# A change to a kernel

A Trainium2 kernel in Tile. Each change is traced through the code before it is run; then its result is given, and at the end why.

## The inputs

From the reference program:

~~~python
D_MODEL = 1024
BATCH = 1
SEQ = 256
DEPTH = 2
N_MIXERS = 2
N_RET_LAYERS = (DEPTH + 1) // 2
N_MLA_LAYERS = DEPTH // 2
ROPE_BASE = 10000.0
NORM_EPS = 1e-6
RET_HEADS = 4
RET_QK_DIM = D_MODEL // RET_HEADS
RET_V_DIM = 2 * RET_QK_DIM
RET_WIDTH = RET_HEADS * RET_V_DIM
RET_CHUNK = 128
MLA_HEADS = 16
MLA_NOPE = 128
MLA_ROPE = 64
MLA_V = 128
Q_LORA = 3 * D_MODEL // 4
KV_LORA = D_MODEL // 4
MLA_WIDTH = MLA_HEADS * MLA_V
Q_BLOCK = 128
PLE_DIM = 256
DEPTH_2 = 1
CONV_CH = D_MODEL // 2
CONV_K = 31
CONV_GROUPS = 8
POOL_CH = D_MODEL // 2
POOL_WINDOWS = (2, 4, 8, 16)
N_POOL_GROUPS = len(POOL_WINDOWS)
POOL_GROUP_CH = POOL_CH // N_POOL_GROUPS
POOL_GROUP_OUT = D_MODEL // N_POOL_GROUPS
N_BRANCH = 2
COL_A_VAL = CONV_CH
COL_A_GATE = 2 * CONV_CH
COL_POOL = 2 * CONV_CH + POOL_CH
COL_GATE_A = COL_POOL + D_MODEL
IN_COLS = COL_POOL + N_BRANCH * D_MODEL
D_FF = ((8 * D_MODEL // 3 + 127) // 128) * 128
FFN_K = 3
ALPHA = (2.0 * DEPTH_2) ** 0.25
LN_EPS = 1e-5
def setup_inputs(seed=0):
    out = dict(first_inputs(seed))
    for name, value in second_inputs(seed + 1).items():
        if name != "x":
            out[name + "_2"] = value
    return out
def setup_inputs(seed=0):
    import zlib
    import numpy as np
    out = dict(_drawn_inputs(seed))
    spreads = {}
    factors = {'post_norm_g': 2.781,
     'ret_gn_g': 3.234,
     'mla_q_norm_g': 5.723,
     'mla_kv_norm_g': 3.746,
     'b_ada_2': 8.0,
     'w_dw_a_2': 3.903,
     'b_dw_a_2': 8.0,
     'ln_a_g_2': 35.102,
     'ln_a_b_2': 64.0,
     'w_pw_a_2': 3.651,
     'pool_scale_2': 64.0,
     'ln1_b_2': 2.856,
     'b_dw_f_2': 27.409,
     'ln2_b_2': 2.832}
    for name, (base, spread) in spreads.items():
        noise = np.random.default_rng([zlib.crc32(name.encode()), seed]).standard_normal(out[name].shape)
        drawn = base * np.exp(spread * noise) if base else spread * noise
        out[name] = __import__('jax').numpy.asarray(drawn.astype(out[name].dtype))
    for name, factor in factors.items():
        out[name] = (out[name] * factor).astype(out[name].dtype)
    return out
~~~

## The kernel

This version passes the check below. Parts that the changes do not touch are left out, as marked.

~~~python
import math
from contextlib import ExitStack
import numpy as np
import concourse.bass as bass
import concourse.tile as tile
from concourse import mybir
from concourse._compat import with_exitstack
from concourse.masks import make_identity
F32 = mybir.dt.float32
F32R = mybir.dt.float32r
I32 = mybir.dt.int32
AF = mybir.ActivationFunctionType
ALU = mybir.AluOpType
ADD, SUB, MUL = ALU.add, ALU.subtract, ALU.mult
AX = mybir.AxisListType
P = 128
S = 256
D = 1024
DB = D // P
RMS_EPS = 1e-6
LN_EPS = 1e-5
ALPHA = 2.0 ** 0.25
NEG = -3.0e38
D_FF = 2816
FB = D_FF // P
NG = 258
VECS = [
# ... lines 28 to 32 left out
VOFF = {}
# ... lines 34 to 37 left out
NV = _o
CSTS = [("dmask", 4 * 384), ("causal", 256), ("rec", 64)]
COFF = {}
# ... lines 41 to 44 left out
NC = _o
def frequencies():
    f = np.empty((P, 2), np.float32)
    for c, half in ((0, 128), (1, 32)):
        e = np.arange(half, dtype=np.float32) / np.float32(half)
        f[:, c] = np.tile(10000.0 ** (-e.astype(np.float64)), P // half)
    return f
def constants():
# ... lines 53 to 64 left out
    cst[:, o + P:o + S] = np.where(k <= q, 0.0, NEG)
    o = COFF["rec"]
    for g, w in enumerate((2, 4, 8, 16)):
        cst[:, o + 16 * g:o + 16 * g + 16] = 1.0 / np.minimum(np.arange(16) + 1, w)
    return cst.astype(np.float32)
@with_exitstack
def tile_kernel(ctx, tc, order, xT, pT, pos, vec, cst, cv, rows, wada, wts, outT):
    nc = tc.nc
    V, A, T, G = nc.vector, nc.scalar, nc.tensor, nc.gpsimd
    cp = ctx.enter_context(tc.tile_pool(name="cp", bufs=1))
    hp_ = ctx.enter_context(tc.tile_pool(name="half", bufs=14))
    wp = ctx.enter_context(tc.tile_pool(name="wp", bufs=5))
    tp = ctx.enter_context(tc.tile_pool(name="tp", bufs=8))
    sp = ctx.enter_context(tc.tile_pool(name="sp", bufs=8))
    pp = ctx.enter_context(tc.tile_pool(name="pp", bufs=8, space=bass.MemoryType.PSUM))
    dp = ctx.enter_context(tc.tile_pool(name="dp", bufs=1, space=bass.MemoryType.DRAM))
    uid = [0]
    def nm(s):
        uid[0] += 1
        return f"{s}_{uid[0]}"
    def bank():
        return pp.tile([P, 512], F32, tag="bank", name=nm("ps"))
    def bank2():
        return bank().rearrange("p (b t) -> p b t", b=2)
    class Blk:
        def __init__(self, nb, dt=F32):
            self.t = [hp_.tile([P, 4, S], dt, tag="half", name=nm("half")) for _ in range((nb + 3) // 4)]
        def __getitem__(self, k):
            return self.t[k // 4][:, k % 4, :]
        def span(self, k, n):
            return self.t[k // 4][:, k % 4:k % 4 + n, :]
        def pair(self, i):
            return self.span(2 * i, 2)
    class Wide(Blk):
        def __init__(self, extra):
            self.t = [hp_.tile([P, 4, S + extra], F32, tag="half", name=nm("half")) for _ in range(2)]
    def two(nb):
        return Blk(nb, F32R), Blk(nb, F32R)
    def vtiles():
        return (hp_.tile([P, 2, 512], F32R, tag="half", name=nm("half")),
                hp_.tile([P, 512], F32, tag="half", name=nm("half")))
    def t2(dt=F32):
        return tp.tile([P, 2, S], dt, tag="t2", name=nm("t2"), bufs=6)
    def t1(dt=F32, tag="t1", bufs=8):
        return tp.tile([P, S], dt, tag=tag, name=nm("t1"), bufs=bufs)
    def small(n):
        return sp.tile([P, n], F32, tag="small", name=nm("sm"), bufs=8)
    class Seq:
        def __init__(self, entries, width=P, parts=True, ready=(), by=None):
            self.e, self.w, self.i, self.parts, self.ready, self.by = entries, width, 0, parts, list(ready), by
        def next(self):
            per = D // self.w
            s = self.i % per
            if s == 0:
                self.h, self.l = load(self.e[self.i:self.i + per], self.w, self.parts, self.ready.pop(0) if self.ready else None, self.by)
            self.i += 1
            sl = slice(s * self.w, (s + 1) * self.w)
            return self.h[:, sl], self.l[:, sl]
    def fetch(entries, width, parts=True, step=D, pinned=False):
        g = len(order)
        order.append((width, list(entries)))
        n = len(entries) * width
        tag, bufs = (("raw", 6), ("wh", 5), ("wl", 5))[0 if parts else [0, 1][g % len([0, 1])]]
        raw = wp.tile([P, D], F32, tag=tag, name=nm("raw"), bufs=bufs)
        for o in range(0, n, step):
            e = min(n, o + step)
            d = nc.sync.dma_start(out=raw[:, o:e], in_=wts[g, :, o:e])
            if pinned:
                tc.keep_in_program_order(d)
        return raw[:, :n]
    def load(entries, width, parts=True, raw=None, by=None):
        if raw is None:
            raw = fetch(entries, width, parts)
        if not parts:
            return raw, raw
        n = raw.shape[1]
        hi = wp.tile([P, D], F32R, tag="wh", name=nm("wh"), bufs=5)[:, :n]
        lo = wp.tile([P, D], F32R, tag="wl", name=nm("wl"), bufs=5)[:, :n]
# ... lines 143 to 145 left out
        else:
            A.copy(hi, raw)
        second.tensor_sub(lo, raw, hi.bitcast(F32))
        return hi, lo
    def nouter(name, ms, kbs, c0=0):
        return [(name, kb * P, c0 + m * P) for m in ms for kb in kbs]
    def split(hi, lo, src, scale=None):
        if scale is None:
            A.copy(hi, src)
            V.tensor_sub(lo, src, hi.bitcast(F32))
        else:
            A.activation(hi, src, AF.Copy, scale=scale)
            V.scalar_tensor_tensor(lo, src, scale, hi.bitcast(F32), MUL, SUB)
    clk = [0.0]
    queue = []
    busy = [False]
    def after(us, fn):
        queue.append((clk[0] + us, fn))
        queue.sort(key=lambda e: e[0])
    mods = {"rate": None, "last": 0.0, "n": 0}
    def mod_rate(us):
        mods["rate"], mods["last"] = us, clk[0]
    def tick(us):
        clk[0] += us
        if busy[0]:
            return
        busy[0] = True
        if mods["rate"] and clk[0] - mods["last"] >= mods["rate"] and mods["n"] < 41:
            mods["last"] = clk[0]
            ada()
        while queue and queue[0][0] <= clk[0]:
            queue.pop(0)[1]()
        busy[0] = False
    def drain():
        busy[0] = True
        while queue:
            due, fn = queue.pop(0)
            clk[0] = max(clk[0], due)
            fn()
        busy[0] = False
    def cols(r):
        return math.prod(r.shape[1:])
    def mm(ps, l, r, first, last):
        T.matmul(ps, l[0], r[0], start=first, stop=False)
        T.matmul(ps, l[0], r[1], start=False, stop=False)
        T.matmul(ps, l[1], r[0], start=False, stop=last)
        tick(3 * cols(r[0]) / 2400.0)
    def mm32(ps, w, r, first, last):
        T.matmul(ps, w, r, start=first, stop=last)
        tick(4 * r.shape[-1] / 2400.0)
    def rhs(pair, kb):
        return pair[0][kb], pair[1][kb]
    xt = Blk(DB)
    vc = cp.tile([P, NV], F32, name="vec")
    posi = tp.tile([P, S], I32, tag="t1", name="posi", bufs=8)
    cs = cp.tile([P, NC], F32, name="cst")
    def load_x(q):
        tc.keep_in_program_order(nc.sync.dma_start(out=xt.pair(q), in_=xT[:, 2 * q:2 * q + 2, :]))
    v0 = [("ret_in", kb * P, 2048) for kb in range(8)]
    tc.keep_in_program_order(nc.sync.dma_start(out=vc, in_=vec))
    load_x(0)
    v0raw = []
    for q in range(3):
        v0raw.append(fetch(v0[2 * q:2 * q + 2], 512, q >= 1, 512 if q == 0 else D, True))
        if q < 2:
            load_x(q + 1)
        if q == 1:
            load_x(3)
    tc.keep_in_program_order(nc.sync.dma_start(out=posi, in_=pos.partition_broadcast(P)))
    ident = cp.tile([P, P], F32, name="ident")
    make_identity(nc, ident)
    ones = cp.tile([P, P], F32, name="ones")
    V.memset(ones, 1.0)
    wu = bank()
    for _ in range(9):
        T.matmul(wu[:, :P], ones, ones, start=True, stop=True)
    eps_r = cp.tile([P, 1], F32, name="eps_r")
    V.memset(eps_r, RMS_EPS)
    eps_l = cp.tile([P, 1], F32, name="eps_l")
    V.memset(eps_l, LN_EPS)
    eps_a = cp.tile([P, 1], F32, name="eps_a")
    V.memset(eps_a, LN_EPS / ALPHA ** 2)
    A.copy(cp.tile([P, 1], F32, name="first"), eps_l)
    def col(name, i, n=1):
        o = VOFF[name] + i
        return vc[:, o:o + n]
    def cc(name, o, n):
        return cs[:, COFF[name] + o:COFF[name] + o + n]
    def sum_pairs(pairs, fold=False):
        tot = None
        for i, p in enumerate(pairs):
            sq = t2()
            A.activation(sq, p, AF.Square)
            if tot is None:
                tot = sq
            elif fold or i < len(pairs) - 1:
                V.tensor_add(tot, tot, sq)
        if fold:
            V.tensor_add(tot[:, 0, :], tot[:, 0, :], tot[:, 1, :])
            return [tot[:, 0:1, :]]
        return [tot, sq] if len(pairs) > 1 else [tot]
    def warm(x):
        A.activation(small(1), x, AF.Abs_reciprocal_sqrt, bias=eps_r)
    class Sums:
        def __init__(self, both, fold):
            self.both, self.fold, self.tot, self.own, self.ps = both, fold, None, False, None
        def feed(self, x):
            sq = t2()
            A.activation(sq, x, AF.Square)
            if self.tot is None:
                self.tot = [sq, x]
                return
            V.tensor_add(self.tot[0], self.tot[0], sq)
            if self.both:
                new = self.tot[1] if self.own else t2()
                V.tensor_add(new, self.tot[1], x)
                self.tot[1], self.own = new, True
        def put(self, pieces, first, last):
            for ps, p in zip(self.ps, pieces):
                n = p.shape[1]
                for b in range(n):
                    T.matmul(ps, ones, p[:, b, :], start=first and b == 0, stop=last and b == n - 1)
        def flush(self):
            if self.ps is not None:
                return
            self.ps = [bank()[:, :S] for _ in range(2 if self.both else 1)]
            warm(self.tot[0][:, 0, 0:1])
            for i, t in enumerate(self.tot if self.fold else []):
                if i == 0 or self.own:
                    V.tensor_add(t[:, 0, :], t[:, 0, :], t[:, 1, :])
                    self.tot[i] = t[:, 0:1, :]
            self.put(self.tot, True, False)
        def end(self, x, last):
            self.flush()
            sq = t2()[:, :x.shape[1], :]
            A.activation(sq, x, AF.Square)
            self.put([sq, x], False, last)
    def sum_mm(ps, pairs):
        bs = [p[:, b, :] for p in pairs for b in range(p.shape[1])]
        for k, x in enumerate(bs):
            T.matmul(ps, ones, x, start=(k == 0), stop=(k == len(bs) - 1))
    def newton(r0, ve, out, eps=None):
        t = t1()
        V.tensor_mul(t, r0, r0)
        u = t1()
        if eps is None:
            V.tensor_mul(u, ve, t)
        else:
            V.scalar_tensor_tensor(u, ve, eps, t, ADD, MUL)
        V.scalar_tensor_tensor(out, u, 3.0, r0, SUB, MUL)
        return out
    def rms_neg2(ps, n, out=None):
        ve = t1()
        V.tensor_scalar(ve, ps, 1.0 / n, RMS_EPS, MUL, ADD)
        r0 = t1()
        A.activation(r0, ps, AF.Abs_reciprocal_sqrt, bias=eps_r, scale=1.0 / n)
        return newton(r0, ve, t1(tag="nr", bufs=3) if out is None else out)
    def ln_stats(ps, n, eps=(eps_l, LN_EPS)):
        mu = t1(tag="mu", bufs=2)
        A.activation(mu, ps[0], AF.Copy, scale=1.0 / n)
        msq = t1()
        A.activation(msq, ps[0], AF.Square, scale=1.0 / n)
        var = t1()
        V.scalar_tensor_tensor(var, ps[1], 1.0 / n, msq, MUL, SUB)
        r0 = t1()
        A.activation(r0, var, AF.Abs_reciprocal_sqrt, bias=eps[0])
        return mu, newton(r0, var, t1(tag="nr", bufs=3), eps=eps[1])
    def bc2(t, n=2):
        return t.unsqueeze(1).to_broadcast([P, n, S])
    mod = cp.tile([P, 48], F32, name="mod")
    sc = cp.tile([P, D], F32, name="siluc")
    def ada_steps():
        def fetch(n):
            ch = sp.tile([P, D], F32, tag="ada1", name=nm("adach"), bufs=2)
            tc.keep_in_program_order(nc.sync.dma_start(out=ch, in_=wada[n * P:(n + 1) * P, :]))
            return ch
        have = [fetch(0), fetch(1)]
# ... lines 323 to 333 left out
    def every(us, n, step):
        def run():
            step()
            if n > 1:
                every(us, n - 1, step)
        after(us, run)
    def ada():
        mods["n"] += 1
        next(ada_it, None)
# ... lines 343 to 347 left out
    MAGIC = 1.5 * 2.0 ** 23
    def trig(fcol, cos_out, sin_out):
# ... lines 350 to 352 left out
        V.tensor_scalar(n, ang, 1.0 / two_pi, MAGIC, MUL, ADD)
        V.tensor_scalar(n, n, MAGIC, None, SUB)
        r = t1()
        V.scalar_tensor_tensor(r, n, -C1, ang, MUL, ADD)
# ... lines 357 to 362 left out
        q = t1()
        V.scalar_tensor_tensor(q, r, math.pi / 2, w, ADD, SUB)
        V.tensor_scalar(q, q, math.pi, -math.pi, ALU.min, ALU.max)
        A.activation(cos_out, q, AF.Sin)
    cosT = cp.tile([P, S], F32, name="cosT")
    sinT = cp.tile([P, S], F32, name="sinT")
    cos4 = cp.tile([P, S], F32, name="cos4")
    sin4 = cp.tile([P, S], F32, name="sin4")
    def prenorm(x, layer, then):
        pair = two(DB)
        for b in range(DB):
            split(pair[0][b], pair[1][b], x[b], col("pre_norm_g", layer * 8 + b))
        def squares():
            sq = sum_pairs([x.pair(b) for b in range(4)], layer == 1)
            after(3.9 if layer else 1.64, lambda: stats(sq))
        def stats(sq):
            ps = bank()[:, :S]
            sum_mm(ps, sq)
            then(rms_neg2(ps, D))
        after(3.33, squares)
        return pair
    rot = tp.tile([P, 2, S], F32, tag="rot", name="rot", bufs=2)
    cosR, sinR = rot[:, 0, :], rot[:, 1, :]
    rc = cp.tile([P, 2], F32, name="rc")
    cosT = t2()
    r0 = {}
    def have_r0(nr):
        r0["nr"] = nr
        for b in range(2):
            dg = t1()
            V.scalar_tensor_tensor(dg[:, :P], ident, -0.5, nr[:, b * P:(b + 1) * P], MUL, MUL, accum_out=rc[:, b:b + 1])
        V.scalar_tensor_tensor(cosR, cosT[:, 0, :], -0.5, nr, MUL, MUL)
        V.scalar_tensor_tensor(sinR, cosT[:, 1, :], -0.5, nr, MUL, MUL)
# ... lines 396 to 398 left out
    xp = prenorm(xt, 0, have_r0)
    after(3.72, lambda: trig(col("freq", 0), cosT[:, 0, :], cosT[:, 1, :]))
    after(21.4, lambda: tc.keep_in_program_order(nc.sync.dma_start(out=cs, in_=cst)))
    def trig4():
        trig(col("freq", 1), cos4, sin4)
        for q in (0, 2):
            V.tensor_scalar(sin4[32 * q:32 * q + 32, :], sin4[32 * q:32 * q + 32, :], -1.0, None, MUL)
    def silu_c():
        tc.keep_in_program_order(nc.sync.dma_start(out=sc, in_=cv.partition_broadcast(P)))
        A.activation(sc, sc, AF.Silu)
    after(12.0, silu_c)
    after(18.0, ada)
    after(30.0, lambda: mod_rate(10))
    after(40.0, trig4)
    ret_g = two(16)
    rs = [dict() for _ in range(4)]
    def ret_v(h):
# ... lines 416 to 426 left out
        v0, v1 = rs[h]["v"] = vtiles()
        split(v0[:, 0, :], v0[:, 1, :], psv[0], rc[:, 0:1])
        A.activation(v1, psv[1], AF.Copy, scale=rc[:, 1:2])
    def ret_gate(h):
        sg = rs[h]["sg"] = Blk(4)
        seq = Seq(nouter("ret_in", range(32 + 4 * h, 36 + 4 * h), range(8)))
        for hf in range(2):
            ps = bank2()
            for b in range(2):
                for kb in range(8):
                    mm(ps[:, b, :], seq.next(), rhs(xp, kb), kb == 0, kb == 7)
            gr = t2()
            V.scalar_tensor_tensor(gr, ps, -0.5, bc2(r0["nr"]), MUL, MUL)
            A.activation(sg.pair(hf), gr, AF.Silu)
    def ret_qk(h):
        for t in range(2):
# ... lines 443 to 452 left out
            if t == 0:
                parts = t2(F32R), t2(F32R)
                split(*parts, r)
            else:
                kp = t2(F32R)
                parts = [kp[:, i, :].rearrange("p (b t) -> p b t", b=2) for i in range(2)]
                split(*parts, r[:, :, :P])
            rs[h][t] = *parts, r
    def ret_scores(h):
# ... lines 462 to 467 left out
        am = tp.tile([P, 384], F32, tag="am", name=nm("am"), bufs=2)
        V.tensor_mul(am, psa[:, :384], cc("dmask", h * 384, 384))
        ah = tp.tile([P, S], F32R, tag="ah", name=nm("ah"), bufs=2)
        al = tp.tile([P, S], F32R, tag="al", name=nm("al"), bufs=2)
        split(ah, al, am[:, :S])
        rs[h]["a"] = ah, al, am[:, S:]
    def ret_av(h):
# ... lines 475 to 478 left out
        for hf in range(2):
            ps = bank2()
            for b in range(2):
                vs = slice((2 * hf + b) * P, (2 * hf + b + 1) * P)
                mm(ps[:, b, :], (v0[:, 0, vs], v0[:, 1, vs]), (ah, al), True, False)
                mm32(ps[:, b, P:], v1[:, vs], a1, False, True)
            pss.append(ps)
        sq = sum_pairs(pss, True)
        for m in range(4):
            V.scalar_tensor_tensor(sg[m], pss[m // 2][:, m % 2, :], col("ret_gn_g", 4 * h + m), sg[m], MUL, MUL)
        def gn():
            pst = bank()[:, :S]
            sum_mm(pst, sq)
            nrg = rms_neg2(pst, 512)
            for hf in range(2):
                sl = sg.pair(hf)
                V.scalar_tensor_tensor(sl, sl, -0.5, bc2(nrg), MUL, MUL)
                split(ret_g[0].pair(2 * h + hf), ret_g[1].pair(2 * h + hf), sl)
        after(7.0, gn)
    for h in range(4):
        ret_v(h)
        ret_qk(h)
        after(7.0, lambda h=h: ret_scores(h))
        ret_gate(h)
        after(2.04, lambda h=h: ret_av(h))
    def out_proj(name, pairs, ka, rate, done, layer):
        ys = proj_banks()
        mod_rate(rate)
        seq = Seq(nouter(name, range(8), range(ka)) + nouter(name, range(8), range(ka, 16)))
        for m in range(8):
            for kb in range(ka):
                mm(ys.at(m), seq.next(), rhs(pairs, kb), ys.starts(m) and kb == 0, False)
        drain()
        mod_rate(None)
        prep = ple_proj(layer)
        for m in range(8):
            for kb in range(ka, 16):
                mm(ys.at(m), seq.next(), rhs(pairs, kb), False, kb == 15 and ys.ends(m))
            if ys.ends(m):
                done(m, ys)
        return ys, prep
    class proj_banks:
        def __init__(self):
            self.b = [bank2() for _ in range(5)]
        def starts(self, m):
            return m % 2 == 0 or m == 7
        def at(self, m):
            return self.b[m // 2][:, m % 2, :] if m < 7 else self.b[4][:, 0, :]
        def ends(self, m):
            return m % 2 == 1 or m == 6
        def piece(self, m):
            return self.b[m // 2] if m < 6 else self.b[m - 3][:, 0:1, :]
    def proj_sums(both, get, key):
        sums = Sums(both, 0)
        def done(m, ys):
            x = get(m, ys)
            if m < 6:
                sums.feed(x)
                if m == 5:
                    after({"r": 2.0, "m": 0.96}[key], sums.flush)
            elif m == 6:
                after({"r": 1.28, "m": 1.06}[key], lambda: sums.end(x, False))
            else:
                drain()
                sums.end(x, True)
        return sums, done
    pgh = cp.tile([P, 16], F32, name="pgh")
    V.tensor_scalar(pgh, col("post_norm_g", 0, 16), -0.5, None, MUL)
    def post(x, ys, sums, layer, prepared, seen=None):
        x1 = Blk(DB)
        def scaled(ks):
            for k in ks:
                A.activation(x1[k], ys.at(k), AF.Copy, scale=pgh[:, layer * 8 + k:layer * 8 + k + 1])
        scaled(range(3))
        nry = rms_neg2(sums.ps[0], D)
        scaled(range(3, DB))
        prj = prepared()
        x1p = two(DB)
        for k, n in ((0, 1), (1, 1), (2, 2), (4, 2), (6, 1), (7, 1)):
            V.tensor_mul(x1.span(k, n), x1.span(k, n), bc2(nry, n))
            V.tensor_add(x1.span(k, n), x1.span(k, n), x.span(k, n))
            split(x1p[0].span(k, n), x1p[1].span(k, n), x1.span(k, n))
        x2 = Blk(DB)
        def fin(ps, k, n):
            sgm = t2()[:, :n, :]
            A.activation(sgm, ps, AF.Sigmoid)
            V.tensor_mul(sgm, sgm, prj.span(k, n))
            V.tensor_add(x2.span(k, n), sgm, x1.span(k, n))
            if seen:
                seen(x2.span(k, n), k)
        half_outer(f"ple_gate{layer}", x1p, fin)
        return x2
    def half_outer(name, xpair, fin, nk=8):
        seq = Seq([(name, kb * P, m * P) for kb in range(nk) for m in range(4)] + nouter(name, range(4, 8), range(nk)))
        ps = [bank2() for _ in range(2)]
# ... lines 574 to 584 left out
    def ple_proj(layer):
        php = [tp.tile([P, 2, S], F32R, tag="fa", name=nm("php"), bufs=3) for _ in range(2)]
        raw = t2()
        nc.gpsimd.dma_start(out=raw, in_=pT[:, 2 * layer:2 * layer + 2, :])
        split(php[0], php[1], raw)
        def prepared():
            seq = Seq(nouter(f"ple_proj{layer}", range(8), range(2)))
            tiles = [seq.next() for _ in range(16)]
            prj = Blk(DB)
            for i in range(4):
                ps = bank2()
                for b in range(2):
                    for kb in range(2):
                        mm(ps[:, b, :], tiles[(2 * i + b) * 2 + kb], (php[0][:, kb, :], php[1][:, kb, :]), kb == 0, kb == 1)
                A.copy(prj.pair(i), ps)
            return prj
        return prepared
    sums, done = proj_sums(False, lambda m, ys: ys.piece(m), "r")
    ys, prep = out_proj("ret_out", ret_g, 12, 1.8, done, 0)
    xt = post(xt, ys, sums, 0, prep)
    gq = cp.tile([P, 8], F32, name="gq")
    V.tensor_scalar(gq[:, :6], col("mla_q_norm_g", 0, 6), 0.25 * 192.0 ** -0.5, None, MUL)
    V.tensor_scalar(gq[:, 6:], col("mla_kv_norm_g", 0, 2), 0.25, None, MUL)
    nr2 = cp.tile([P, S], F32, name="nr2")
    krs = t1(tag="krs", bufs=1)
    kr = [tp.tile([P, 2, S], F32R, tag="rot", name=nm("kr"), bufs=2) for _ in range(2)]
    def rope4(src, put):
        sw = t1()
        for q in range(4):
            A.copy(sw[32 * q:32 * q + 32, :], src[32 * (q ^ 1):32 * (q ^ 1) + 32, :])
        a = t1()
        V.tensor_mul(a, src, cos4)
        V.tensor_mul(sw, sw, sin4)
        V.tensor_add(a, a, sw)
        put(a)
    def put_kr(a):
        for e in range(2):
            own, other = slice(64 * e, 64 * e + 64), slice(64 - 64 * e, 128 - 64 * e)
            for part in kr:
                nc.gpsimd.memset(part[other, e, :].bitcast(F32), 0.0)
            split(kr[0][own, e, :], kr[1][own, e, :], a[own])
    r1 = {}
    def have_r1(nr):
        r1["nr"] = nr
        V.tensor_mul(nr2, nr, nr)
    lat = two(8)
    def lora(banks, sq, n, first):
# ... lines 632 to 637 left out
        A.activation(rs0, v, AF.Abs_reciprocal_sqrt, bias=eps_r)
# ... lines 639 to 641 left out
        for i in range(nt):
            cr = t1()
            V.scalar_tensor_tensor(cr, banks[i // 2][:, i % 2, :], gq[:, first + i:first + i + 1], rr, MUL, MUL)
            split(lat[0][first + i], lat[1][first + i], cr)
    pskr = bank()[:, :S]
    pskv = bank2()
# ... lines 648 to 654 left out
    rope4(krs, put_kr)
    sqkv = sum_pairs([pskv], True)
    after(3.5, lambda: lora([pskv], sqkv, 256, 6))
    cqb = []
    seq = Seq(nouter("mla_in", range(6), range(8)))
    for i in range(3):
        ps = bank2()
# ... lines 662 to 664 left out
        cqb.append(ps)
    cqs = sum_pairs(cqb, True)
    after(4.0, lambda: lora(cqb, cqs, 768, 0))
    sgs = {}
    seq_g = Seq(nouter("mla_in", range(16), range(8), 1088))
    def mla_gate(p):
        if p % 2 == 0:
            sgs[p // 2] = Blk(4)
        ps = bank2()
        for b in range(2):
            for kb in range(8):
                mm(ps[:, b, :], seq_g.next(), rhs(xp, kb), kb == 0, kb == 7)
        gr = t2()
        V.scalar_tensor_tensor(gr, ps, -0.5, bc2(r1["nr"]), MUL, MUL)
        A.activation(sgs[p // 2].pair(p % 2), gr, AF.Silu)
    mla_g = two(16)
    causal = cc("causal", 0, 256)
    def lat_rhs(kb, first=0):
        return lat[0][first + kb], lat[1][first + kb]
# ... lines 684 to 687 left out
    def mla_proj(p):
        st = hd[p]
        psr = bank()[:, :S]
        for kb in range(6):
            mm(psr, seq_q.next(), lat_rhs(kb), kb == 0, kb == 5)
        qr = st["qr"] = (t1(F32R, "qrh", 2), t1(F32R, "qrl", 2))
        rope4(psr, lambda a: split(qr[0], qr[1], a))
        psq = bank2()
        for b in range(2):
            for kb in range(6):
                mm(psq[:, b, :], seq_q.next(), lat_rhs(kb), kb == 0, kb == 5)
        qk0 = st["qk0"] = t2().rearrange("p x (b t) -> p x b t", b=2)
        qp = t2(F32R).rearrange("p x (b t) -> p x b t", b=2)
        qn = st["qn"] = [qp[:, i] for i in range(2)]
        split(*qn, psq[:, :, P:])
        A.copy(qk0[:, 0], psq[:, :, :P])
        psk = bank2()
        for b in range(2):
            for kb in range(2):
                mm(psk[:, b, :], seq_k.next(), lat_rhs(kb, 6), kb == 0, kb == 1)
        kn = st["kn"] = (t2(F32R), t2(F32R))
        split(kn[0], kn[1], psk)
        A.copy(qk0[:, 1], psk[:, :, :P])
        psv = bank2()
        ws = [seq_v.next() for _ in range(2)]
        for b in range(2):
            bs = slice(b * P, (b + 1) * P)
            for kb in range(2):
                c = lat_rhs(kb, 6)
                mm(psv[:, b, :], (c[0][:, bs], c[1][:, bs]), ws[kb], kb == 0, kb == 1)
        v = st["v"] = t2(F32R), t1()
        split(v[0][:, 0, :], v[0][:, 1, :], psv[:, 0, :])
        A.copy(v[1], psv[:, 1, :])
    def mla_scores(p):
        st = hd[p]
        qn, kn, qr, qk0 = st["qn"], st["kn"], st["qr"], st["qk0"]
        st["p"] = []
        ps0 = bank()[:, :S].rearrange("p (e t) -> p e t", e=2)
        mm(ps0, (qr[0][:, :P], qr[1][:, :P]), (kr[0][:, :, :P], kr[1][:, :, :P]), True, False)
        ps1 = bank2()
        mm(ps1, (qr[0][:, P:], qr[1][:, P:]), kr, True, False)
        for e in range(2):
            mm32(ps0[:, e, :], qk0[:, 0, e, :], qk0[:, 1, e, :], False, e == 1)
        for e in range(2):
            mm(ps1[:, e, :], (qn[0][:, e, :], qn[1][:, e, :]), (kn[0][:, e, :], kn[1][:, e, :]), False, e == 1)
        for e in range(2):
            sm = tp.tile([P, 384], F32, tag="am", name=nm("sm"), bufs=2)
            mx = small(2)
            V.tensor_tensor_reduce(sm[:, :P], ps0[:, e, :], causal[:, P:], 1.0, NEG, ADD, ALU.max, mx[:, 0:1])
            V.tensor_tensor_reduce(sm[:, P:], ps1[:, e, :], causal, 1.0, NEG, ADD, ALU.max, mx[:, 1:2])
            ngm = small(2)
            V.tensor_scalar(ngm, mx, -1.0, None, MUL)
            ssum = small(2)
            A.activation(sm[:, :P], sm[:, :P], AF.Exp, bias=ngm[:, 0:1], accum_out=ssum[:, 0:1])
            A.activation(sm[:, P:], sm[:, P:], AF.Exp, bias=ngm[:, 1:2], accum_out=ssum[:, 1:2])
            rin = small(2)
            V.reciprocal(rin, ssum)
            for i, part in enumerate((sm[:, :P], sm[:, P:])):
                if 0 >> (2 * (p > 3) + i) & 1:
                    A.activation(part, part, AF.Copy, scale=rin[:, i:i + 1])
                else:
                    V.tensor_scalar(part, part, rin[:, i:i + 1], None, MUL)
            st["p"].append(sm)
        after(8.8, lambda: mla_turn(p))
    def mla_turn(p):
        st = hd[p]
        st["a"] = []
        for e in range(2):
            sm = st["p"][e]
            pst = bank()
            for i in range(3):
                T.transpose(pst[:, i * P:(i + 1) * P], sm[:, i * P:(i + 1) * P], ident)
            ah = tp.tile([P, S], F32R, tag="ah", name=nm("ah"), bufs=2)
            al = tp.tile([P, S], F32R, tag="al", name=nm("al"), bufs=2)
            split(ah, al, pst[:, :S])
            a1 = tp.tile([P, P], F32, tag="a1", name=nm("a1"), bufs=2)
            A.copy(a1, pst[:, S:384])
            st["a"].append((ah, al, a1))
        after(3.2, lambda: mla_av(p))
    def mla_av(p):
        st = hd[p]
        v0, v1 = st["v"]
        pso = bank2()
        for e in range(2):
            ah, al, a1 = st["a"][e]
            vs = slice(e * P, (e + 1) * P)
            mm(pso[:, e, :], (v0[:, 0, vs], v0[:, 1, vs]), (ah, al), True, False)
            mm32(pso[:, e, P:], v1[:, vs], a1, False, True)
        gt = t2()
        V.tensor_mul(gt, pso, sgs[p // 2].pair(p % 2))
        split(mla_g[0].pair(p), mla_g[1].pair(p), gt)
    mod_rate(7.61)
    ng = 0
    for p in range(8):
        while ng < [3, 4, 6, 8, 8, 8, 8, 8][p]:
            mla_gate(ng)
            ng += 1
        if p == 4:
            mod_rate(12.84)
        mla_proj(p)
        after(3.07, lambda p=p: mla_scores(p))
    sums, done = proj_sums(False, lambda m, ys: ys.piece(m), "m")
    ys, prep = out_proj("mla_out", mla_g, 12, 2.27, done, 1)
    sumt = Sums(True, 1)
    st = {}
    def seen(x, k):
        if k < 6:
            sumt.feed(x)
            if k == 4:
                after(4.16, sumt.flush)
        elif k == 6:
            after(2.2, lambda: sumt.end(x, False))
        else:
            after(2.3, lambda: stats_in(x))
    def stats_in(x):
        sumt.end(x, True)
        st["in"] = ln_stats(sumt.ps[::-1], D)
    xt = post(xt, ys, sums, 1, prep, seen)
    while mods["n"] < 41:
        ada()
    s1 = cp.tile([P, 16], F32, name="s1")
    ms = cp.tile([P, 16], F32, name="ms")
    def mod_scales(w):
        sl = slice(8 * w, 8 * w + 8)
        V.tensor_scalar(s1[:, sl], mod[:, 8 + 24 * w:16 + 24 * w], 1.0, None, ADD)
        V.tensor_scalar(ms[:, sl], s1[:, sl], -0.5, None, MUL)
    lng = cp.tile([P, 20], F32, name="lng")
    for i, n, c in ((0, "ln1_g_2", 8), (16, "ln_a_g_2", 4)):
        V.tensor_scalar(lng[:, i:i + c], col(n, 0, c), -0.5, None, MUL)
    def modulate(x, which, mu, nrl, pairs, pair, raw=None):
        shift = mod[:, 24 * which:24 * which + 8]
        for i in pairs:
            t = t2()
            V.tensor_sub(t, x.pair(i), bc2(mu))
            V.tensor_mul(t, t, bc2(nrl))
            for b in range(2):
                k = 2 * i + b
                m1 = ms[:, 8 * which + k:8 * which + k + 1]
                A.activation(pair[0][k], t[:, b, :], AF.Identity, bias=shift[:, k:k + 1], scale=m1)
                if raw is None:
                    full = t[:, b, :]
                    V.tensor_scalar(full, t[:, b, :], m1, shift[:, k:k + 1], MUL, ADD)
                else:
                    full = raw[k]
                    A.activation(full, t[:, b, :], AF.Identity, bias=shift[:, k:k + 1], scale=m1)
                V.tensor_sub(pair[1][k], full, pair[0][k].bitcast(F32))
    def ahead(extra):
        w = Wide(len(extra))
        for c, src in enumerate(extra):
            for h in range(2):
                A.copy(w.t[h][:, :, S + c], src[:, 4 * h:4 * h + 4])
        return w
    def ahead_mm(name, tiles, w, n, k_outer=4):
        first, rest = tiles[:k_outer], tiles[k_outer:]
        seq = Seq([(name, kb * P, m * P) for kb in range(8) for m in first] + nouter(name, rest, range(8)), parts=False)
        banks = [bank()[:, :S + n] for _ in first]
        for kb in range(8):
            for b in banks:
                mm32(b, seq.next()[0], w[kb], kb == 0, kb == 7)
        for _ in rest:
            banks.append(bank()[:, :S + n])
            for kb in range(8):
                mm32(banks[-1], seq.next()[0], w[kb], kb == 0, kb == 7)
        return banks
    def k_outer(name, tiles, pair):
        seq = Seq([(name, kb * P, m * P) for kb in range(8) for m in tiles])
        banks = [bank2() for _ in range(len(tiles) // 2)]
        for kb in range(8):
            for i in range(len(tiles)):
                mm(banks[i // 2][:, i % 2, :], seq.next(), rhs(pair, kb), kb == 0 and i % 2 == 0, kb == 7 and i % 2 == 1)
        return banks
# ... lines 859 to 862 left out
    pab = ahead_mm("w_in2", [0, 4, 1, 5], xs, 2)
    mu, nrl = st["in"]
    hraw = Blk(DB)
    hp = two(DB)
    modulate(xt, 0, mu, nrl, range(3), hp, hraw)
    def ahead_out(ps):
        u = small(2)
        A.activation(u, ps[:, S:S + 2], AF.Copy, scale=-1.0)
        w = small(1)
        A.copy(w, ps[:, S + 1:S + 2])
        t = t1()
        V.scalar_tensor_tensor(t, mu, u[:, 0:1], ps[:, :S], MUL, ADD)
        V.scalar_tensor_tensor(t, t, -0.5, nrl, MUL, MUL)
        return t, w
    apad = sp.tile([P, 4, 30 + S], F32, tag="ada1", name="apad", bufs=2)
    nc.gpsimd.memset(apad[:, :, :30], 0.0)
    def ptile():
        t = sp.tile([P, 16 + S], F32, tag="lv", name=nm("lv"), bufs=2)
        nc.gpsimd.memset(t[:, :16], 0.0)
        return t
    upt = sp.tile([P, 4, 16 + S], F32, tag="ada0", name="upad", bufs=1)
    nc.gpsimd.memset(upt[:, :, :16], 0.0)
    up = [upt[:, g, :] for g in range(4)]
    acc = Blk(4)
    accp = [bank2() for _ in range(2)]
    def conv_steps():
        n = 0
        for i0 in (0, 2):
            own = accp[i0 // 2]
            for k in range(31):
                w = [col("w_dw_a_2", 4 * k + i) for i in (i0, i0 + 1)]
                to = acc.pair(i0 // 2) if k == 30 else own
                n += 14
                if k == 0:
                    for b in range(2):
                        A.activation(own[:, b, :], apad[:, i0 + b, 0:S], AF.Identity, bias=col("b_dw_a_2", i0 + b), scale=w[b])
                elif n >= 16:
                    t = t2()
                    for b in range(2):
                        A.activation(t[:, b, :], apad[:, i0 + b, k:k + S], AF.Copy, scale=w[b])
                    V.tensor_add(to, own, t)
                else:
                    for b in range(2):
                        V.scalar_tensor_tensor(to[:, b, :], apad[:, i0 + b, k:k + S], w[b], own[:, b, :], MUL, ADD)
                n %= 16
                if i0 == 2 and k == 2:
                    ln_a_first()
                if i0 == 2 and k == 30:
                    after(0.6, ln_a)
                yield
    conv_it = conv_steps()
    def conv():
        next(conv_it, None)
    def glu(ps, i):
        sgm = t1()
        A.activation(sgm, ps[:, 1, :], AF.Sigmoid)
        V.tensor_mul(apad[:, i, 30:], ps[:, 0, :], sgm)
    def glu_ahead(i):
        gt, gw = ahead_out(pab[2 * i + 1])
        A.activation(gt, gt, AF.Sigmoid, bias=gw)
        vt, vw = ahead_out(pab[2 * i])
        V.scalar_tensor_tensor(apad[:, i, 30:], vt, vw, gt, ADD, MUL)
    glu_ahead(0)
    glu_ahead(1)
    modulate(xt, 0, mu, nrl, range(3, 4), hp, hraw)
    every(0.9, 62, conv)
    pab = k_outer("w_in2", [2, 6, 3, 7], hp)
    for i in (2, 3):
        glu(pab[i - 2], i)
    def in_tile(ps, m, parts, by=None):
        seq = Seq(nouter("w_in2", [m], range(8)), parts=parts, by=by)
        for kb in range(8):
            if parts:
                mm(ps, seq.next(), rhs(hp, kb), kb == 0, kb == 7)
            else:
                mm32(ps, seq.next()[0], hraw[kb], kb == 0, kb == 7)
    for i in range(2):
        ps = bank2()
        for b in range(2):
            in_tile(ps[:, b, :], 8 + 2 * i + b, i > 0, (G, G))
        for b in range(2):
            A.copy(up[2 * i + b][:, 16:], ps[:, b, :])
    pq = Blk(4)
    def pool(g):
        w = 2 << g
        s = up[g]
        for i in range(g + 1):
            n = ptile()
            G.tensor_add(n[:, 16:], s[:, 16:], s[:, 16 - (1 << i):16 + S - (1 << i)])
            s = n
        V.scalar_tensor_tensor(pq[g][:, 16:], s[:, 32:], 1.0 / w, up[g][:, 32:], MUL, SUB)
        f = small(16)
        V.tensor_mul(f, s[:, 16:32], cc("rec", 16 * g, 16))
        V.tensor_sub(pq[g][:, 0:16], f, up[g][:, 16:32])
        split(pqp[0][g], pqp[1][g], pq[g])
    yap = two(4)
    la = {}
    def ln_a_first():
        la["ps"] = bank()[:, :S], bank()[:, :S]
        sq = t2()
        A.activation(sq, acc.pair(0), AF.Square)
        def sums():
            for ps, q in zip(la["ps"], (acc.pair(0), sq)):
                for b in range(2):
                    T.matmul(ps, ones, q[:, b, :], start=(b == 0), stop=False)
        after(2.0, sums)
    def ln_a():
        sq = t2()
        A.activation(sq, acc.pair(1), AF.Square)
        for ps, q in zip(la["ps"], (acc.pair(1), sq)):
            for b in range(2):
                T.matmul(ps, ones, q[:, b, :], start=False, stop=(b == 1))
        mu, nrl = ln_stats(la["ps"], 512)
        for i in range(2):
            t = t2()
            V.tensor_sub(t, acc.pair(i), bc2(mu))
            V.tensor_mul(t, t, bc2(nrl))
            for b in range(2):
                k = 2 * i + b
                A.activation(t[:, b, :], t[:, b, :], AF.Silu, bias=col("ln_a_b_2", k), scale=lng[:, 16 + k:17 + k])
                split(yap[0][k], yap[1][k], t[:, b, :])
    pqp = two(4)
    for g in range(4):
        after(6.4 * g + 3.54, lambda g=g: pool(g))
    sab = Blk(16)
    def pool_out():
        seq = Seq([("w_pool", 0, m * P) for m in range(8)])
        for i in range(4):
            ps = bank2()
            for b in range(2):
                mm(ps[:, b, :], seq.next(), rhs(pqp, i), True, True)
            for b in range(2):
                k = 2 * i + b
                V.scalar_tensor_tensor(sab[8 + k], ps[:, b, :], col("pool_scale_2", k), sab[8 + k], MUL, MUL)
    for i in range(8):
        j = (i + 4) % 8
        ps = bank2()
        for b in range(2):
            in_tile(ps[:, b, :], 12 + 2 * j + b, i not in (0, 4, 7), (G, G) if i % 2 else None)
        A.activation(sab.pair(j), ps, AF.Sigmoid)
        if i == 3:
            pool_out()
    drain()
    mgp = two(DB)
    def fin_pw(ps, k, n):
        t = t2()[:, :n, :]
        V.tensor_mul(t, ps, sab.span(k, n))
        V.tensor_add(t, t, sab.span(8 + k, n))
        split(mgp[0].span(k, n), mgp[1].span(k, n), t)
    half_outer("w_pw", yap, fin_pw, 4)
    z = Blk(DB)
    ga = cp.tile([P, 8], F32, name="ga")
    V.tensor_scalar(ga, mod[:, 16:24], 1.0 / ALPHA, None, MUL)
    mod_scales(1)
    gs = cp.tile([P, 8], F32, name="gs")
    V.tensor_mul(gs, s1[:, 8:16], col("ln1_g_2", 0, 8))
    ge = small(24)
    V.tensor_scalar(ge[:, 0:8], gs, -1.0, None, MUL)
    V.scalar_tensor_tensor(ge[:, 8:16], s1[:, 8:16], -0.5, col("ln1_b_2", 0, 8), MUL, MUL)
    V.tensor_scalar(ge[:, 16:24], s1[:, 8:16], 0.5, None, MUL)
    zs = ahead([ge[:, 0:8], ge[:, 8:16], ge[:, 16:24], mod[:, 24:32]])
    sumz = Sums(True, 1)
    def fin_mix(ps, k0, n):
        for b in range(n):
            k = k0 + b
            V.scalar_tensor_tensor(z[k], ps[:, b, :], ga[:, k:k + 1], xt[k], MUL, ADD)
            A.activation(zs[k][:, :S], z[k], AF.Copy, scale=gs[:, k:k + 1])
        if n == 2:
            sumz.feed(z.span(k0, 2))
            if k0 == 4:
                after(4.16, sumz.flush)
        else:
            if k0 == 7:
                drain()
                after(2.03, lambda: (sumz.end(z.span(7, 1), True), ln_1()))
            else:
                after(1.0, lambda: sumz.end(z.span(6, 1), False))
    def ln_affine(src, stats, gi, bname, dst, dve, lag, then):
        mu, nrl = stats
        pieces = ((0, 2), (2, 2), (4, 2), (6, 1), (7, 1)) if lag else [(0, 1), (1, 1), (2, 2), (4, 2), (6, 1), (7, 1)]
        for i, (k, n) in enumerate(pieces):
            t = t2()[:, :n, :]
            sub = V.tensor_sub(t, src.span(k, n), bc2(mu, n))
            if i >= 9:
                tc.keep_in_program_order(sub)
            V.tensor_mul(t, t, bc2(nrl, n))
            for b in range(n):
# ... lines 1050 to 1054 left out
            if lag and i:
                then(*pieces[i - 1])
            if not lag or i == len(pieces) - 1:
                then(k, n)
    x1 = Blk(DB)
    sumx = Sums(True, 0)
    def ln_2():
        sumx.flush()
        for k in (6, 7):
            sumx.end(x1.span(k, 1), k == 7)
        st["x1"] = ln_stats(sumx.ps[::-1], D)
    def ln_1():
        st["z"] = ln_stats(sumz.ps[::-1], D, (eps_a, LN_EPS / ALPHA ** 2))
        def part(k, n):
            if n == 2:
                sumx.feed(x1.span(k, 2))
        ln_affine(z, st["z"], 0, "ln1_b_2", x1, [1, 3, 5, 7], True, part)
        after(10.0, ln_2)
    half_outer("w_out2", mgp, fin_mix)
    NA = 3
    pup = ahead_mm("w_up", [m for i in range(NA) for m in (i, FB + i)], zs, 4)
    mu1, nr1 = st["z"]
    drain()
    mu2, nr2x = st["x1"]
    hp = two(DB)
    modulate(x1, 1, mu2, nr2x, range(4), hp)
    fa = [tp.tile([P, 2, S + 4], F32, tag="fa", name=nm("fa"), bufs=3) for _ in range(NA)]
    for i in range(NA):
        for b in range(2):
            A.copy(fa[i][:, b, :], pup[2 * i + b])
    def up_ahead(i):
        t = t2()
        for b in range(2):
            src = fa[i][:, b, :]
            v = t[:, b, :]
            V.scalar_tensor_tensor(v, src[:, :S], 0.25, tok[0], MUL, MUL)
            for j in range(3):
                V.scalar_tensor_tensor(v, tok[j + 1], src[:, S + j:S + j + 1], v, MUL, ADD)
            V.tensor_scalar(v, v, src[:, S + 3:S + 4], None, ADD)
            yield
        up_tail(i, t)
        yield
# ... lines 1097 to 1114 left out
    def up_tail(i, ps):
        t = t2()
        for b in range(2):
            m = b * FB + i
            w = [col("w_dw_f_2", 44 * k + m) for k in range(3)]
            A.activation(t[:, b, :], ps[:, b, :], AF.Identity, bias=col("b_dw_f_2", m), scale=w[2])
            V.scalar_tensor_tensor(t[:, b, 1:], ps[:, b, :S - 1], w[1], t[:, b, 1:], MUL, ADD)
            V.scalar_tensor_tensor(t[:, b, 2:], ps[:, b, :S - 2], w[0], t[:, b, 2:], MUL, ADD)
        A.activation(t[:, 1, :], t[:, 1, :], AF.Gelu_apprx_tanh)
        f = t1()
        V.tensor_mul(f, t[:, 0, :], t[:, 1, :])
        split(fp[0][i], fp[1][i], f)
    fp = two(FB)
    ups = k_outer("w_up", [NA, FB + NA, NA + 1, FB + NA + 1], hp)
# ... lines 1129 to 1132 left out
        ps = bank2()
# ... lines 1134 to 1137 left out
    late = late_steps()
    after(1.12, lambda: every(2.6, 3 * NA + 8, lambda: next(late)))
    kbs = list(range(NA, FB)) + list(range(NA))
    ka = 17
    seq = Seq([("w_down", kb * P, 512 * n) for kb in kbs for n in range(2)], 512)
    chunks = [[(0, 512), (512, 512)], [(0, 512), (512, 256), (768, 256)]]
    ps = {(tb, o): bank()[:, :w] for tb in range(2) for o, w in chunks[tb]}
    ws = {}
    def down(tb, o, w, kb):
        if kb not in ws:
            ws[kb] = [seq.next() for _ in range(2)]
        b = slice(tb * P, (tb + 1) * P)
        parts = [part[:, o % 512:o % 512 + w] for part in ws[kb][o // 512]]
        mm(ps[tb, o], (fp[0][kb][:, b], fp[1][kb][:, b]), parts, kb == kbs[0], kb == kbs[-1])
# ... lines 1152 to 1156 left out
    def row(src):
        t = hp_.tile([P, D], F32, tag="half", name=nm("half"))
        nc.gpsimd.dma_start(out=t, in_=src.partition_broadcast(P))
        return t
    g2 = dp.tile([D], F32, name="g2")
# ... lines 1162 to 1164 left out
    A.activation(lnr, lnr, AF.Copy, scale=-0.5)
    for tb in range(2):
        zt = [t2().rearrange("p b t -> p (b t)") for _ in range(2)]
        nb = 2 if tb == 0 else 4
        bn = small(6 * nb).rearrange("p (n s) -> p n s", n=nb)
        for o, w in chunks[tb]:
            xT = bank()[:, :w]
# ... lines 1172 to 1179 left out
            for q in range(o, o + w, step):
                V.bn_stats(bn[:, q // step, :], t[:, q - o:q - o + step])
        mv = small(2)
        V.bn_aggr(mv, bn)
        r0 = small(1)
        A.activation(r0, mv[:, 1:2], AF.Abs_reciprocal_sqrt, bias=eps_l)
        sq, r = small(1), small(1)
        V.tensor_mul(sq, r0, r0)
        V.scalar_tensor_tensor(sq, mv[:, 1:2], LN_EPS, sq, ADD, MUL)
        V.scalar_tensor_tensor(r, sq, 3.0, r0, SUB, MUL)
        if tb == 0:
            nmr = small(1)
            V.scalar_tensor_tensor(nmr, mv[:, 0:1], -1.0, r, MUL, MUL)
        for n in range(2):
# ... lines 1194 to 1198 left out
            else:
                V.scalar_tensor_tensor(zt[n], zt[n], mv[:, 0:1], lnr[:, c], SUB, MUL)
                V.scalar_tensor_tensor(zt[n], zt[n], r, lnb[:, c], MUL, ADD)
            nc.sync.dma_start(out=outT[tb, :, c], in_=zt[n])
def kernel(**inputs):
    import concourse.bacc as bacc
    from concourse.bass_utils import run_bass_kernel_spmd
    a = {n: np.asarray(v) for n, v in inputs.items()}
    def blocks(m):
        t, f = m.shape
        return np.ascontiguousarray(m.T.reshape(f // P, P, t).transpose(1, 0, 2))
    vec = np.empty((P, NV), np.float32)
    vec[:, VOFF["freq"]:VOFF["freq"] + 2] = frequencies()
    for n, c in VECS[:-1]:
        vec[:, VOFF[n]:VOFF[n] + c] = a[n].reshape(c, P).T
    mla_in = a["mla_w_in"][0]
    rope_cols = mla_in[:, 1024:1088]
# ... lines 1216 to 1247 left out
    aps = [nc.dram_tensor(f"in_{n}", *shapes[n], kind="ExternalInput").ap() for n in arrays]
    out = nc.dram_tensor("out_0", (2, P, D), F32, kind="ExternalOutput").ap()
# ... lines 1250 to 1262 left out
~~~

## The check

Each version is built for the chip and then run in the instruction-level simulator with its race detector on. The run must end, and the outputs must be finite and agree with the reference within bounds. A version can fail by a data race, a semaphore race, a deadlock, NaN or inf, wrong values, a read of memory that it has not written, or a refusal by the build. The simulator fills memory that was never written with NaN and refuses most reads of bytes that still belong to an earlier tile. Tile gives a tile its slot at its first write; tiles of one tag take their slots in the order in which the code first writes them, while other ready work may be reordered; a deadlock over slots is found when the kernel is built.

## Change 1, to the kernel above

~~~diff
--- before.py
+++ after.py
@@ -202,7 +202,9 @@
     def load_x(q):
         tc.keep_in_program_order(nc.sync.dma_start(out=xt.pair(q), in_=xT[:, 2 * q:2 * q + 2, :]))
     v0 = [("ret_in", kb * P, 2048) for kb in range(8)]
-    tc.keep_in_program_order(nc.sync.dma_start(out=vc, in_=vec))
+    def load_vec(a, b):
+        tc.keep_in_program_order(nc.sync.dma_start(out=vc[:, a:b], in_=vec[:, a:b]))
+    load_vec(0, 16)
     load_x(0)
     v0raw = []
     for q in range(3):
@@ -211,6 +213,7 @@
             load_x(q + 1)
         if q == 1:
             load_x(3)
+            load_vec(16, NV)
     tc.keep_in_program_order(nc.sync.dma_start(out=posi, in_=pos.partition_broadcast(P)))
     ident = cp.tile([P, P], F32, name="ident")
     make_identity(nc, ident)
@@ -247,8 +250,9 @@
     def warm(x):
         A.activation(small(1), x, AF.Abs_reciprocal_sqrt, bias=eps_r)
     class Sums:
-        def __init__(self, both, fold):
-            self.both, self.fold, self.tot, self.own, self.ps = both, fold, None, False, None
+        def __init__(self, both, fold, table=True):
+            self.both, self.fold, self.table = both, fold, table
+            self.tot, self.own, self.ps = None, False, None
         def feed(self, x):
             sq = t2()
             A.activation(sq, x, AF.Square)
@@ -269,7 +273,8 @@
             if self.ps is not None:
                 return
             self.ps = [bank()[:, :S] for _ in range(2 if self.both else 1)]
-            warm(self.tot[0][:, 0, 0:1])
+            if self.table:
+                warm(self.tot[0][:, 0, 0:1])
             for i, t in enumerate(self.tot if self.fold else []):
                 if i == 0 or self.own:
                     V.tensor_add(t[:, 0, :], t[:, 0, :], t[:, 1, :])
@@ -788,19 +793,18 @@
         after(3.07, lambda p=p: mla_scores(p))
     sums, done = proj_sums(False, lambda m, ys: ys.piece(m), "m")
     ys, prep = out_proj("mla_out", mla_g, 12, 2.27, done, 1)
-    sumt = Sums(True, 1)
+    sumt = Sums(True, 1, False)
     st = {}
     def seen(x, k):
         if k < 6:
             sumt.feed(x)
-            if k == 4:
-                after(4.16, sumt.flush)
-        elif k == 6:
-            after(2.2, lambda: sumt.end(x, False))
         else:
-            after(2.3, lambda: stats_in(x))
-    def stats_in(x):
-        sumt.end(x, True)
+            st[k] = x
+        if k == 7:
+            after(2.3, stats_in)
+    def stats_in():
+        for k in (6, 7):
+            sumt.end(st[k], k == 7)
         st["in"] = ln_stats(sumt.ps[::-1], D)
     xt = post(xt, ys, sums, 1, prep, seen)
     while mods["n"] < 41:
@@ -939,7 +943,7 @@
     for i in range(2):
         ps = bank2()
         for b in range(2):
-            in_tile(ps[:, b, :], 8 + 2 * i + b, i > 0, (G, G))
+            in_tile(ps[:, b, :], 8 + 2 * i + b, False)
         for b in range(2):
             A.copy(up[2 * i + b][:, 16:], ps[:, b, :])
     pq = Blk(4)
@@ -950,11 +954,11 @@
             n = ptile()
             G.tensor_add(n[:, 16:], s[:, 16:], s[:, 16 - (1 << i):16 + S - (1 << i)])
             s = n
-        V.scalar_tensor_tensor(pq[g][:, 16:], s[:, 32:], 1.0 / w, up[g][:, 32:], MUL, SUB)
-        f = small(16)
-        V.tensor_mul(f, s[:, 16:32], cc("rec", 16 * g, 16))
-        V.tensor_sub(pq[g][:, 0:16], f, up[g][:, 16:32])
-        split(pqp[0][g], pqp[1][g], pq[g])
+        G.tensor_scalar(pq[g][:, 16:], s[:, 32:], 1.0 / w, None, MUL)
+        G.tensor_mul(pq[g][:, :16], s[:, 16:32], cc("rec", 16 * g, 16))
+        G.tensor_sub(pq[g], pq[g], up[g][:, 16:])
+        A.copy(pqp[0][g], pq[g])
+        G.tensor_sub(pqp[1][g], pq[g], pqp[0][g].bitcast(F32))
     yap = two(4)
     la = {}
     def ln_a_first():
@@ -998,7 +1002,7 @@
         j = (i + 4) % 8
         ps = bank2()
         for b in range(2):
-            in_tile(ps[:, b, :], 12 + 2 * j + b, i not in (0, 4, 7), (G, G) if i % 2 else None)
+            in_tile(ps[:, b, :], 12 + 2 * j + b, i not in (4, 7), (G, G) if i in (0, 1, 3, 5) else None)
         A.activation(sab.pair(j), ps, AF.Sigmoid)
         if i == 3:
             pool_out()
~~~

### Trace

1. Hunks in order.
 - `load_vec(0, 16)` and `load_vec(16, NV)` replace one DMA into `vc`: SBUF columns only.
 - `Sums` gains `table`; `flush` calls `warm` only if it is set.
 - `sumt` is built with `table=False`. `seen` stores pieces 6 and 7 in `st[6]`, `st[7]`, and `stats_in` ends both. Tags t2 and bank are touched.
 - The two `up` iterations use `parts=False`, reading `hraw` with fp32 weights (tags raw and wh).
 - `pool` moves to GpSimd, with ScalarE writing the high part. `small(16)` is gone.
 - In the `sab` loop, i=0 becomes a split-weight iteration, so the non-split ones are 4 and 7. `by` becomes `(G, G)` for i in 0, 1, 3, 5.

2. `vc`: is any column read before it is written? Columns 0 to 15 are written before the first `load_x`, and 16 to NV inside `if q == 1`, before `posi`. The readers in code, such as those in `prenorm` and `pgh`, come much later, so Tile makes each reader wait on the DMA that wrote it. The ranges [0,16) and [16,NV) leave no gap. The column layout is left out, but it does not matter for correctness.

3. `Sums` without `warm`: `warm` wrote only a throwaway `small(1)`. No value depended on it. The Trainium skill (ScalarE activation LUTs) says that a back-end pass places a load before every activation that needs one, so only time changes.

4. `seen`/`stats_in`: who flushes now? `end` begins with `self.flush()`, and `flush` returns early only when `ps` is set. Pieces 0, 2 and 4 are fed. `st[6]` and `st[7]` are set by the single-block pieces, which the old branches for 6 and 7 also assumed (`half_outer` is partly unseen). In `stats_in`, k=6 flushes with start on the first matmul of each bank and then adds without stop; k=7 adds with stop. The integer keys do not collide with "in", "z" or "x1".

5. When does `stats_in` fire, and are there banks? It is due 2.3 after piece 7, as before. `ahead_mm` ticks 4·258/2400 = 0.43 per fp32 matmul, 32 of them, so it fires well before `mu, nrl = st["in"]`. Four `ahead_mm` banks plus two sum banks make six of eight, and the sums are free after `ln_stats`. For t2, two totals are held out of six slots; the squares and `sgm` tiles drain without needing them. No cycle shows.

6. `up` tiles: `in_tile(..., False)` takes `mm32(ps, seq.next()[0], hraw[kb], ...)`. `hraw` is filled for all 8 blocks by the two `modulate` calls. Each call is one fetch of 8·128 = 1024 columns, as before, so the g numbering is unchanged. `hraw` is still last read at i=7 and `hp` at i=6, so the half-tag lifetimes stay.

7. `pool` operands: `pq[g][:, 16:]` is 240 wide, and `s[:, 32:]` is 272−32 = 240. The first 16 columns use `s[:, 16:32]` times `rec`. Then all 256 subtract `up[g][:, 16:]`, 256 wide. Algebra is unchanged. All operands are SBUF, so the ban on GpSimd in PSUM is not touched. The in-place subtract names equal ranges, and Tile orders the G→A→G chain. The lv tiles (2 slots) are each released by the next add or by the final reads, all on G. Nothing is wrong inside the function.

8. When is `pool(g)` emitted, compared with its reader? It is queued by `after(6.4 * g + 3.54, lambda g=g: pool(g))`, so pool(3) is due 19.2 + 3.54 = 22.74 after the registration clock. The reader is `pool_out()`, called directly `if i == 3`, with no `drain()` before it. So emission order rests on the tick count, and the last hunk alters ticks.

9. Tick count before the change. A split matmul ticks 3·256/2400 = 0.32, and an fp32 one 4·256/2400 = 0.4267. Each i makes 2·8 = 16 calls. Old i=0 was fp32: 6.827; i=1,2,3 split: 3·5.12 = 15.36. Total 22.187 on entering `pool_out`. Its own `mm` calls add 0.32 each: after two, 22.83 ≥ 22.74, so pool(3) was emitted during group 0, before group 3 was read.

10. Tick count after. i=0 is now split, since `i not in (4, 7)` is true for 0, 1, 2 and 3. Total 64·0.32 = 20.48 on entering `pool_out`. The clock after its calls: 20.80, 21.12 (group 0), 21.44, 21.76 (group 1), 22.08, 22.40 (group 2). Group 3, b=0: `mm` emits its three `T.matmul` first, at clock 22.40, reading `rhs(pqp, 3)`, that is `pqp[0][3]` and `pqp[1][3]`; then the tick gives 22.72, still below 22.74. Group 3, b=1 emits its matmuls too, and only then does the tick reach 23.04 and run pool(3).

11. Does anything else advance the clock or write `pqp[3]` earlier? Queued `conv`, `ln_a_first`, its `sums`, and `ln_a` use `T.matmul` directly or no matmul at all, so they do not tick. `ada` is off: `mod_rate(None)` was set in `out_proj`, and `mods["n"]` is 41. The only `drain()` comes after the loop. Pools 0, 1 and 2 (3.54, 9.94, 16.34) fire inside the i=0..3 loop. `pqp` is written only in `pool`. Nothing closes this.

12. Consequence: `pqp = two(4)` gives one half tile each for high and low; blocks 0 to 2 are written by then, and block 3 is not. Tile tracks accesses in code order, so it sees no earlier write for the read to wait on and orders pool(3)'s write after it. The half slot has been used by earlier tiles, so block 3's bytes still carry one of them, or were never written. The simulator refuses the former and fills the latter with NaN.

13. The remaining place: `(G, G)` for i=0 uses the same GpSimd weight split as i=1, 3 and 5, over SBUF tiles; the first half of that branch in `load` is left out. No fault shows there.

14. Weighing: every other hunk closes on its lines. The fault in step 10 is certain on every schedule, because it is fixed by emission order: two sets of matmuls read `pqp` block 3 before anything writes it. The expected first failure is a read of bytes not written by their own tile. NaN downstream would be the alternative reading, and wrong values a further one.

Verdict before the run: it reads memory that it has not written, or goes out of bounds (chance of passing: 4 in 100).

### Result

The version read memory that it had not written, or went out of bounds.

~~~text
RuntimeError: Attempt to read data for sbuf tensor half_1213_6795 (id: 1069) accessed memory that's potentially conflicting with
  - half_1081_6061 (line 91, id: 949)
~~~

## Trying a fix

Step 10 found it: `pool_out` reads block 3 of `pqp` before `pool(3)` is emitted. `half_1213_6795` is likely `pqp[0]`, whose unwritten bytes still hold `half_1081_6061`. The repair must queue `pool(3)` earlier; a 5.6 step makes it due at 20.34.

~~~diff
--- before.py
+++ after.py
@@ -988,5 +988,5 @@
     pqp = two(4)
     for g in range(4):
-        after(6.4 * g + 3.54, lambda g=g: pool(g))
+        after(5.6 * g + 3.54, lambda g=g: pool(g))
     sab = Blk(16)
     def pool_out():
~~~

The loop reaches 64·0.32 = 20.48 on entering `pool_out`, so all four pools, due at 3.54, 9.14, 14.74 and 20.34, are emitted before its first matmul. `pool` reads only `up` and `cs`, written earlier. Its slots in tags half and lv keep their order. The remaining risk is a fault in the new GpSimd chain or in `stats_in` that the stop hid, which seems small. Chance of passing: 88 in 100.

The patched version passed the check.

The run bears out that releasing `pool(3)` earlier cures the fault, with no other stop behind it (pools 1 and 2 also move earlier, but they were already emitted before `pool_out`); the patched version was not run on a chip. It gives up only the 6.4 spacing of the pools, and the order still rests on ticks. Direct calls of `pool` before `pool_out()` would fix it in the code. The forecast's "`pool` reads only `up` and `cs`" is too narrow: it also reads tiles that it has itself written, such as `pq[g]`. No hunk was tested alone.

## Why change 1 failed

The deciding rule is Tile's: it takes dependences in the order in which instructions are written, so a write emitted after its reader is ordered after the read. Before change 1 only the tick count protected these lines: the fp32 iteration at i=0 made the clock run 1.71 further before `pool_out`. A chip would be harmed too (not run): those matmuls would multiply stale bytes into `sab`.

The trace in hindsight. The forecast was right. Steps 9 and 10 decided it and hold when recounted. Step 11's claim that nothing else ticks or writes `pqp` holds for the stretch between registration and `pool_out`. The result settles step 12's alternative: the bytes conflicted with an earlier tile. Step 4 leaned on partly left-out `half_outer`, step 13 on left-out lines of `load`; the patched version passed with both hunks in place.

To carry over. Where deferred work is released by an estimated clock, and a change alters how many ticks precede a direct reader, recount the clock at that reader against each due time, including that a matmul helper emits before it ticks.
